# A change to a kernel

A Trainium2 kernel in Tile. Each change is traced through the code before it is run; then its result is given, and at the end why.

## The inputs

From the reference program:

~~~python
D_MODEL = 1024
BATCH = 1
SEQ = 1024
DEPTH = 1
LRU_WIDTH = D_MODEL
LRU_HEADS = 16
LRU_HEAD_DIM = LRU_WIDTH // LRU_HEADS
CONV_WIDTH = 4
LRU_C = 8.0
S5_WIDTH = D_MODEL // 2
S5_GROUP = 16
S5_GROUPS = S5_WIDTH // S5_GROUP
S5_STATE = 64
D_FF = 2816
EPS = 1e-6
N_MOD = 9
IN_COLS = 2 * LRU_WIDTH + S5_WIDTH + 2 * D_MODEL
kernel_name = 'hybrid_rglru_s5_macaron_adaln'
~~~

The reference program's inputs, by name, type and shape:

~~~text
x: float32 [1, 1024, 1024]
c: float32 [1, 1024]
mod_w: float32 [1, 1024, 9216]
mod_b: float32 [1, 9216]
norm1_g: float32 [1, 1024]
ffn1_w_up: float32 [1, 1024, 5632]
ffn1_w_down: float32 [1, 2816, 1024]
norm2_g: float32 [1, 1024]
w_in: float32 [1, 1024, 4608]
b_in: float32 [1, 4608]
conv_w: float32 [1, 4, 1024]
conv_b: float32 [1, 1024]
lru_w_r: float32 [1, 16, 64, 64]
lru_b_r: float32 [1, 1024]
lru_w_i: float32 [1, 16, 64, 64]
lru_b_i: float32 [1, 1024]
lru_lambda: float32 [1, 1024]
proj_a: float32 [1, 1024, 1024]
s5_a_re: float32 [1, 32, 64]
s5_a_im: float32 [1, 32, 64]
s5_log_dt: float32 [1, 32]
s5_b_re: float32 [1, 32, 64, 16]
s5_b_im: float32 [1, 32, 64, 16]
s5_c_re: float32 [1, 32, 16, 64]
s5_c_im: float32 [1, 32, 16, 64]
s5_d: float32 [1, 512]
glu_w: float32 [1, 512, 512]
glu_b: float32 [1, 512]
proj_b: float32 [1, 512, 1024]
w_out: float32 [1, 1024, 1024]
norm3_g: float32 [1, 1024]
ffn2_w_up: float32 [1, 1024, 5632]
ffn2_w_down: float32 [1, 2816, 1024]
final_g: float32 [1024]
~~~

## The kernel

This version passes the check below. Parts that the changes do not touch are left out, as marked.

~~~python
from bisect import bisect_left
from contextlib import ExitStack, contextmanager
from heapq import heappop, heappush
import concourse.bass as bass
import concourse.tile as tile
from concourse import mybir
from concourse._compat import with_exitstack
from concourse.masks import make_identity
F32 = mybir.dt.float32
F32R = mybir.dt.float32r
BF16 = mybir.dt.bfloat16
AF = mybir.ActivationFunctionType
ALU = mybir.AluOpType
P = 128
D = 1024
ND = D // P
S = 1024
H = 512
FF = 2816
NF = FF // P
EPS = 1e-6
# ... lines 22 to 27 stand in the diff
}
PARTS = (6, 6, 6, 4)
COLS = {}
_n = 0
for _name, _w in (
    ("norm1_g", 8), ("norm2_g", 8), ("norm3_g", 8), ("final_g", 8), ("mod_b", 72),
    ("b_in", 36), ("conv_w", 32), ("conv_b", 8), ("lru_b_r", 8), ("lru_b_i", 8),
    ("lru_lambda", 8), ("glu_b", 4), ("s5_d", 16), ("s5_a_re", 16), ("s5_a_im", 16),
# ... lines 36 to 40 left out
class Plan:
    ENGINES = {"vector": "DVE", "scalar": "ACT", "gpsimd": "POOL", "tensor": "PE", "sync": "SP"}
    LATENCY = {
        "vector": (127, 130), "scalar": (143, 130), "gpsimd": (102, 190), "tensor": (0, 120),
    }
    TABLES = {
        AF.Silu: "silu", AF.Sigmoid: "sigmoid", AF.Exp: "exp", AF.Tanh: "exp",
        AF.Sqrt: "sqrt", AF.Gelu_apprx_tanh: "gelu",
    }
    class Engine:
        def __init__(self, plan, name):
            self.plan, self.name = plan, name
        def __getattr__(self, method):
            return lambda *a, **k: self.plan.record(self.name, method, a, k)
    def __init__(self, nc, slots, pools):
        self.nc, self.slots, self.pools = nc, slots, pools
        self.ops = []
        self.tag, self.shape, self.home, self.tiles = {}, {}, {}, {}
        self.history, self.first = {}, {}
        self.open, self.early = None, 0
        for name in self.ENGINES:
            setattr(self, name, self.Engine(self, name))
    @contextmanager
    def group(self):
        self.open = []
        yield
        calls, self.open = self.open, None
        if calls:
            self.add(calls)
# ... lines 70 to 74 left out
    def record(self, engine, method, args, kwargs):
        call = (engine, method, args, kwargs)
        if self.open is None:
            self.add([call])
        else:
            self.open.append(call)
# ... lines 81 to 91 left out
    def add(self, calls):
        reads, writes = [], []
        for _, _, args, kwargs in calls:
            aps = [(i == 0, a) for i, a in enumerate(args)]
            aps += [(k == "accum_out", a) for k, a in kwargs.items()]
            for w, a in aps:
                if hasattr(a, "offset") and hasattr(a, "tensor"):
                    (writes if w else reads).append(self.span(a))
        n = len(self.ops)
# ... lines 101 to 105 left out
        for name, box in reads:
            ws, rs = self.history.setdefault(name, ([], []))
            deps.update(o for b, o in ws if hit(b, box))
            rs.append((box, n))
# ... lines 110 to 115 left out
        tiles = {name for name, _ in reads + writes if name in self.tag}
        deps.update(self.first.setdefault(t, n) for t in tiles)
        deps.discard(n)
        self.ops.append((calls, deps, tiles, n - self.early))
    def cost(self, call, table):
        engine, method, args, kwargs = call
        out = args[0]
        n = 1
        for s in out.shape[1:]:
            n *= s
        psum = any(
            getattr(a, "space", None) == bass.MemoryType.PSUM for a in args[1:]
        )
        if engine == "tensor":
            rhs = kwargs.get("rhs", args[1] if len(args) > 1 else None)
            return max(60.0, n * (1.7 if rhs.dtype == F32 else 0.421)), table
        if engine == "scalar":
            t = table
            if method == "activation":
                t = self.TABLES.get(args[2], table)
            return 95 + 0.84 * n + (60 if len(kwargs) else 0) + (1285 if t != table else 0), t
        if engine == "gpsimd":
            if method == "memset":
                return 45.0, table
            return 60 + n * (0.95 if method == "tensor_scalar" else 2.3), table
        rate = {
            "reciprocal": 6.3, "memset": 0.3, "tensor_copy": 0.55, "tensor_scalar": 0.78,
# ... lines 143 to 148 stand in the diff
        users = [[] for _ in ops]
        waits = [len(o[1]) for o in ops]
        left = {}
        for n, (_, deps, tiles, _) in enumerate(ops):
            for d in deps:
                users[d].append(n)
            for t in tiles:
                left[t] = left.get(t, 0) + 1
        needs = [[] for _ in ops]
        for t, n in self.first.items():
            needs[n].append(t)
        free = {g: list(range(b))[::-1] for g, b in self.slots.items()}
        queue = {g: sorted(n for t, n in self.first.items() if self.tag[t] == g) for g in free}
        ready = {e: [] for e in self.ENGINES}
        engine = [o[0][0][0] for o in ops]
        for n in range(n_ops):
            if not waits[n]:
                heappush(ready[engine[n]], (ops[n][3], n))
        busy = {e: False for e in self.ENGINES}
        table, dma_free, done = None, 0.0, 0
        events, order, now = [], [], 0.0
        def fits(n):
            want = {}
            for t in needs[n]:
                want[self.tag[t]] = want.get(self.tag[t], 0) + 1
            return all(
                len(free[g]) - k >= bisect_left(queue[g], n) for g, k in want.items()
            )
        while done < n_ops:
# ... lines 178 to 220 stand in the diff
            while events and events[0][0] <= now:
                _, _, e, n, kind = heappop(events)
                if kind == 0:
                    busy[e] = False
                    continue
                if kind == 2:
                    done += 1
                    for t in ops[n][2]:
                        left[t] -= 1
                        if not left[t]:
                            free[self.tag[t]].append(self.home[t][1])
                dma = ops[n][0][0][1] == "dma_start"
                for u in users[n]:
                    if (engine[u] == engine[n] and not dma) != (kind == 1):
                        continue
                    waits[u] -= 1
                    if not waits[u]:
                        heappush(ready[engine[u]], (ops[u][3], u))
        self.length = now
        return order
# ... lines 241 to 244 left out
    def issue(self, tc):
        with tc.manual_schedule():
            for n in self.order():
                calls, _, names, _ = self.ops[n]
                for t in names:
                    if self.first[t] == n:
                        home = self.home[t]
                        tag, shape, dt = self.tag[t], *self.shape[t]
                        self.tiles[t] = self.pools[tag].tile(
                            shape, dt, tag=f"{tag}{home[1]}", name=f"{t}_in", bufs=1
                        )
                for engine, method, args, kwargs in calls:
                    getattr(getattr(self.nc, engine), method)(
                        *map(self.place, args), **{k: self.place(v) for k, v in kwargs.items()}
                    )
class Layer:
    def __init__(self, ctx, tc, io):
        self.tc, self.io = tc, io
        self.uid = 0
        self.const = ctx.enter_context(tc.tile_pool(name="const", bufs=1))
        self.sp = ctx.enter_context(tc.tile_pool(name="act", bufs=1))
        self.pp = ctx.enter_context(
            tc.tile_pool(name="psum", bufs=1, space=bass.MemoryType.PSUM)
        )
        self.nc = Plan(
            tc.nc, {t: b for t, (b, _) in TAGS.items()},
            {t: self.pp if t == "ps" else self.sp for t in TAGS},
        )
        self.dp = ctx.enter_context(tc.tile_pool(name="dram", bufs=1, space=bass.MemoryType.DRAM))
    def name(self, s):
        self.uid += 1
        return f"{s}_{self.uid}"
    def new(self, tag, n=None, dt=F32):
        shape = [P, n or TAGS[tag][1]]
        t = self.nc.pools[tag].tile(shape, dt, tag=f"{tag}0", name=self.name(tag))
        self.nc.tag[t.name], self.nc.shape[t.name] = tag, (shape, dt)
        return t
    def act(self, dt=F32):
        return self.new("act", dt=dt)
    def tmp(self, dt=F32, n=H):
        return self.new("tmp", n, dt)
    def bank(self):
        return self.new("ps")
    def split_pair(self, src, n=H):
        t = self.new("mw", dt=F32R)
# ... lines 290 to 292 left out
    def con(self, s, shape, dt=F32):
        return self.const.tile(shape, dt, tag=s, name=s)
    def col(self, name, i, n=1):
        a, _ = COLS[name]
        return self.cols[:, a + i : a + i + n]
    def weight(self, src, n=1024):
        with self.nc.ahead(WEIGHTS_AHEAD):
            raw = self.new("wr")
            self.nc.sync.dma_start(raw[:, :n], src)
            return [self.split_weight(raw[:, c : min(c + 512, n)]) for c in range(0, n, 512)]
    def split_weight(self, raw, act=False):
        n = raw.shape[1]
        hi = self.new("wh", dt=F32R)[:, :n]
        lo = self.new("wl", dt=F32R)[:, :n]
# ... lines 307 to 322 left out
    def products(self, banks, w, c, xs, first, last, onto=False):
        hi, lo = w[c // 512]
        cols = slice(c % 512, c % 512 + P)
        with self.nc.group():
            for ps, x in zip(banks, xs):
                self.mm(ps, hi[:, cols], x[0], first, False, onto)
                self.mm(ps, hi[:, cols], x[1], False, False, onto)
            for ps, x in zip(banks, xs):
                self.mm(ps, lo[:, cols], x[0], False, last, onto)
    def split(self, src, into=None):
        hi, lo = into or (self.act(F32R), self.act(F32R))
        self.nc.scalar.activation(hi, src, AF.Copy)
        self.nc.vector.tensor_sub(lo, src, hi.bitcast(F32))
        return hi, lo
    def pair_weights(self, srcs):
        nc = self.nc
        n = srcs[0].shape[1] // 2
        with nc.ahead(WEIGHTS_AHEAD):
            a, b = self.new("wr"), self.new("wr")
            nc.sync.dma_start(a[:, : 2 * n], srcs[0])
            nc.sync.dma_start(b[:, : 2 * n], srcs[1])
            a1, a2, b1, b2 = a[:, :n], a[:, n : 2 * n], b[:, :n], b[:, n : 2 * n]
            w = {1: self.split_weight(a1, True)}
            s1 = self.new("re")[:, :n]
            nc.gpsimd.tensor_add(s1, b1, b2)
            nc.gpsimd.tensor_sub(b1, a1, b1)
            nc.gpsimd.tensor_sub(a1, s1, a1)
            w[6] = self.split_weight(a1, True)
            w[2] = self.split_weight(a2, True)
            nc.gpsimd.tensor_sub(a2, a2, a1)
            w[7] = self.split_weight(b1, True)
            w[5] = self.split_weight(s1, True)
            w[4] = self.split_weight(b2, True)
            w[3] = self.split_weight(a2, True)
            return {k: [v] for k, v in w.items()}
    def pair_operands(self, b11, b21, b12, b22, known):
        nc = self.nc
        xs = {k: [] for k in range(1, 8)}
        xs.update(known)
        for i, (p, q, r, s) in enumerate(zip(b11, b21, b12, b22)):
            t1, t2 = self.act(), self.act()
            nc.vector.tensor_sub(t1, r, p)
            nc.gpsimd.tensor_sub(t2, s, t1)
            nc.gpsimd.tensor_sub(r, s, r)
# ... lines 367 to 374 stand in the diff
        nc = self.nc
        def product(ps, k, onto=False):
            n = len(xs[k])
            for i in range(n):
                self.products([ps], w[k], i * P, [xs[k][i]], not onto and i == 0, i == n - 1, onto)
        a, b, c, d = (self.bank() for _ in range(4))
        s1, u2, s5 = self.tmp(), self.tmp(), self.tmp()
        product(a, 1)
        nc.scalar.activation(s1, a, AF.Copy)
        product(b, 6)
        nc.vector.tensor_add(u2, b, s1)
        product(a, 2, True)
        product(b, 7, True)
        nc.vector.tensor_add(s1, b, s1)
        product(c, 5)
        nc.scalar.activation(s5, c, AF.Copy)
        product(d, 4)
        nc.gpsimd.tensor_add(s5, s1, s5)
        nc.vector.tensor_sub(s1, s1, d)
        product(c, 3, True)
        nc.vector.tensor_add(u2, c, u2)
        return a, u2, s1, s5
    def modulation(self, i, d, tag="mw"):
        nc = self.nc
        raw = self.new(tag)
        nc.sync.dma_start(raw, self.io["mod_w"][i * 8 + d])
        m = self.mods[:, i * 8 + d : i * 8 + d + 1]
        nc.vector.scalar_tensor_tensor(
            self.tmp(BF16, D), raw, 1.0, self.cact, ALU.mult, ALU.mult, accum_out=m
        )
        nc.vector.tensor_add(m, m, self.col("mod_b", i * 8 + d))
        kind, l = i % 3, i // 3
        if kind == 1:
            g = self.gsc[:, l * 8 + d : l * 8 + d + 1]
            nc.vector.scalar_tensor_tensor(
                g, m, 1.0, self.col(f"norm{l + 1}_g", d), ALU.add, ALU.mult
# ... lines 411 to 413 left out
    def mod(self, i, d):
        return self.mods[:, i * 8 + d : i * 8 + d + 1]
    def square(self, st, x, d):
# ... lines 417 to 419 left out
        if st[0] is None:
            st[0] = sq
        else:
            acc = self.act()
            (nc.vector if d == ND - 1 else nc.gpsimd).tensor_add(acc, st[0], sq)
            st[0] = acc
    def rstd(self, st):
        nc = self.nc
        hi, lo = self.tmp(F32R), self.tmp(F32R)
# ... lines 429 to 434 left out
    def rstd_of(self, ps):
        nc = self.nc
        root = self.tmp()
        nc.scalar.activation(root, ps, AF.Sqrt, bias=self.eps, scale=1.0 / D)
# ... lines 439 to 441 left out
    def modulated(self, x, r, l, d):
        nc = self.nc
        t = self.tmp()
        nc.vector.scalar_tensor_tensor(
            t, x, self.gsc[:, l * 8 + d : l * 8 + d + 1], r, ALU.mult, ALU.mult
        )
        hi, lo = self.act(F32R), self.act(F32R)
        sh = self.mod(3 * l, d)
        nc.scalar.activation(hi, t, AF.Identity, bias=sh)
        nc.vector.scalar_tensor_tensor(lo, t, sh, hi.bitcast(F32), ALU.add, ALU.subtract)
        return hi, lo
    def modulate(self, x, r, l, d, pool=False):
        nc = self.nc
        nc.vector.scalar_tensor_tensor(
            x, x, self.gsc[:, l * 8 + d : l * 8 + d + 1], r, ALU.mult, ALU.mult
        )
        hi, lo = self.act(F32R), self.act(F32R)
        nc.scalar.activation(x, x, AF.Identity, bias=self.mod(3 * l, d))
        nc.scalar.activation(hi, x, AF.Copy)
        (nc.gpsimd if pool else nc.vector).tensor_sub(lo, x, hi.bitcast(F32))
        return hi, lo
    def gate(self, f, h, a, b, pa):
        nc = self.nc
        s = self.tmp() if pa else a
        nc.scalar.activation(s, a, AF.Silu)
        nc.vector.tensor_mul(s, s, b)
        nc.sync.dma_start(self.g_d[f][:, h * H : (h + 1) * H], s)
    def lead(self, srcs, u, done):
        ws = [self.weight(src) for src in srcs]
        banks = [self.bank() for _ in ws]
        for k in range(ND):
            for w, b in zip(ws, banks):
                self.products([b], w, k * P, [u[0][k]], k == 0, k == ND - 1)
        for i, b in enumerate(banks):
            done(0, i, b)
        for i, w in enumerate(ws):
            b = self.bank()
            for k in range(ND):
                self.products([b], w, k * P, [u[1][k]], k == 0, k == ND - 1)
            done(1, i, b)
    def up_first(self, w_up, u):
        held = {}
        def done(h, i, b):
            if i % 2 == 0:
                held[h, i] = b
            else:
                self.gate(i // 2, h, held[h, i - 1], b, True)
        self.lead([w_up[i] for i in range(4)], u, done)
    def tile_of(self, w, k_tiles, xs, c0=0, stride=P):
        b = [self.bank(), self.bank()]
        for k in range(k_tiles):
            c = c0 + k * stride
            self.products(b, w, c, [xs[0][k], xs[1][k]], k == 0, k == k_tiles - 1)
        return b
    def up(self, w_up, u, t, side):
        xs = self.pair_operands(
            t[0][:4], t[0][4:], t[1][:4], t[1][4:], {1: u[0][:4], 2: u[0][4:], 3: u[1][4:]}
        )
        for f in range(2, NF):
            c11, c12, c21, c22 = self.pair(self.pair_weights([w_up[2 * f], w_up[2 * f + 1]]), xs)
            self.gate(f, 0, c11, c21, True)
            self.gate(f, 1, c12, c22, False)
            side(f)
    def down(self, w_down, x, gain, on_x, side):
        nc = self.nc
        f0 = 0
        for n in PARTS:
            last = f0 + n == NF
            with nc.ahead(GATED_AHEAD):
                gs = []
                for k in range(f0, f0 + n):
                    g = []
                    for h in range(2):
                        t = self.act()
                        nc.sync.dma_start(t, self.g_d[k][:, h * H : (h + 1) * H])
                        g.append(self.split(t))
                    gs.append(g)
# ... lines 519 to 524 left out
            def load(d):
                return self.weight(w_down[d][:, f0 * P : (f0 + n) * P], n * P)
            if not last:
                for d in range(ND):
                    b = self.tile_of(load(d), n, [[g[h] for g in gs] for h in range(2)])
# ... lines 530 to 532 left out
            else:
                ws = []
                for h in range(2):
                    for d in range(ND):
# ... lines 537 to 543 left out
class Small:
    MAGIC = 12582912.0
    def __init__(self, L, t, n):
        self.nc = L.nc
        self.free = [t[:, k : k + n] for k in range(0, t.shape[1], n)]
    def new(self):
        return self.free.pop(0)
# ... lines 551 to 620 left out
    def cmul(self, a, b, out=None):
        re, im = out if out is not None else (self.new(), self.new())
# ... lines 623 to 639 left out
def s5_setup(L):
    nc = L.nc
    L.stv_d = L.dp.tile([8, P, 1024], F32, name="stv_d")
    L.sty_d = L.dp.tile([8, P, 1536], F32, name="sty_d")
    L.e_d = L.dp.tile([8, P, 1024], F32, name="e_d")
    L.decay = L.con("decay", [P, 16])
    L.ident = L.con("ident", [P, P])
    st = {}
    def params():
# ... lines 649 to 665 left out
        den, t2 = v.mul(a_re, a_re), v.mul(a_im, a_im)
        v.add(den, t2, out=den)
# ... lines 668 to 679 left out
        for _ in range(3):
            pw.append(v.cmul(pw[-1], lam))
# ... lines 682 to 684 left out
        for _ in range(2):
            yield
            re = L.act()
            tb = re.rearrange("p (c q a) -> p c q a", c=2, q=16)
            nc.vector.memset(tb[:, 0, :, 0:1], 1.0)
            nc.vector.memset(tb[:, 1, :, 0:1], 0.0)
            tm = L.tmp().rearrange("p (k q a) -> p k q a", k=2, q=16)
# ... lines 692 to 702 left out
            tabs.append(tb)
# ... lines 704 to 718 left out
        tm = L.tmp().rearrange("p (c q h) -> p c q h", c=2, q=16)
# ... lines 720 to 728 left out
    def blocks(out, t, src, q, signs):
# ... lines 730 to 732 left out
        tm = L.tmp().rearrange("p (k q j h) -> p k q j h", k=4, q=2, j=4)
# ... lines 734 to 748 left out
    def unit(n):
# ... lines 750 to 755 left out
        cb = L.new("cb")
# ... lines 757 to 765 left out
    def products(n):
        q = 2 * n
        z, y, cb = st.pop(n)
# ... lines 769 to 782 left out
        t = L.tmp()[:, :256]
# ... lines 784 to 793 left out
        for p in range(2):
            nc.vector.scalar_tensor_tensor(
                tv[:, p], L.ident, L.col("s5_d", q + p), tv[:, p], ALU.mult, ALU.add
            )
        nc.scalar.dma_start(L.sty_d[n][:, :1024], L.split_pair(y))
        nc.scalar.dma_start(L.sty_d[n][:, 1024:], L.split_pair(t, 256))
    def phases(n):
        q = 2 * n
        low, high = st["tabs"]
        e = L.new("mw")
        for o, (i, j), op in ((0, (0, 1), ALU.subtract), (1, (1, 0), ALU.add)):
            h, t = e[:, o * H : (o + 1) * H], L.tmp()
# ... lines 806 to 821 left out
def softplus_scales(L):
    v = Small(L, L.tmp(), 8)
    lam = L.col("lru_lambda", 0, 8)
# ... lines 825 to 828 left out
    inv = v.new()
    L.nc.vector.reciprocal(inv, den)
    z = v.mul(e, inv)
    z2 = v.mul(z, z)
    q = v.series([1.0 / i for i in (19, 17, 15, 13, 11, 9, 7, 5, 3)], z2)
    v.stt(q, 1.0, z, ALU.add, ALU.mult, out=q)
    v.ts(neg, 0.0, ALU.max, out=neg)
    sp = v.stt(q, 2.0, neg, ALU.mult, ALU.add)
    L.nsp, L.psp = L.con("nsp", [P, 8]), L.con("psp", [P, 8])
# ... lines 838 to 850 stand in the diff
    def mods(self, n):
        for _ in range(n):
            if self.pend:
                self.L.modulation(*self.pend.pop(0))
    def w_in(self, i):
        return self.L.weight(self.L.io["w_in"][i])
    def put_xb(self, m, h, ps):
        L, nc = self.L, self.nc
        t = L.tmp()
        nc.scalar.activation(
            t.rearrange("p (j c) -> p c j", j=4), ps.rearrange("p (c j) -> p c j", j=4),
            AF.Identity, bias=L.col("b_in", 16 + m),
# ... lines 863 to 866 left out
    def s5_load(self, n):
        L, nc = self.L, self.nc
        m, q = n // 2, (n % 2) * 2
        xs = L.act()
        for j in range(4):
            nc.sync.dma_start(
                xs[32 * j : 32 * j + 32].rearrange("p (q c) -> p q c", q=2),
                self.xb_d[m].rearrange("(q h) j c -> j h q c", q=4)[j, :, q : q + 2],
# ... lines 875 to 881 stand in the diff
    def constant(self, src, k):
        t = self.L.act(F32R)
        self.nc.sync.dma_start(t.bitcast(F32), src[:, k * 512 : k * 512 + 512])
        return t
    def s5_state(self, n):
        L, nc = self.L, self.nc
        x, w, er, ei = self.s5[n]
        vs = []
        for c in range(2):
# ... lines 891 to 895 left out
            vs.append(b)
        gs = []
        for (a, b), op in (((0, 1), ALU.add), ((1, 0), ALU.subtract)):
            g, t = L.act(), L.tmp()
            nc.vector.tensor_mul(g, vs[a], er)
            nc.vector.tensor_mul(t, vs[b], ei)
            nc.gpsimd.tensor_tensor(g, g, t, op)
            gs.append(g)
# ... lines 904 to 909 left out
        for (a, b), op in (((0, 1), ALU.subtract), ((1, 0), ALU.add)):
            f, t = L.tmp(), L.tmp()
            nc.gpsimd.tensor_mul(f, gs[a], er)
            nc.gpsimd.tensor_mul(t, gs[b], ei)
            o = L.tmp()
            ov = o.rearrange("p (q c) -> p q c", q=2)
            fv = f.rearrange("p (q c) -> p q c", q=2)
            tv = t.rearrange("p (q c) -> p q c", q=2)
# ... lines 918 to 924 stand in the diff
        L, nc = self.L, self.nc
        m, q = n // 2, (n % 2) * 2
        x, hs, wy, wt = self.s5.pop(n)
        b = L.bank()
        for p in range(2):
            cs = slice(p * 256, p * 256 + 256)
            for i, (w, k, v) in enumerate((
                (wt, p * P, x), (wy, p * P, hs[0]), (wy, (2 + p) * P, hs[1]),
# ... lines 933 to 936 left out
        y = L.tmp()
        nc.scalar.activation(y, b, AF.Gelu_apprx_tanh)
# ... lines 939 to 943 left out
    def glu(self):
        L, nc = self.L, self.nc
        ys, sp = [], [[], []]
        for k in range(4):
            t = [L.act(), L.act()]
            for g in range(2):
                nc.sync.dma_start(
                    t[g].rearrange("p (j c) -> p j c", j=2), self.y_d[k][:, 2 * g : 2 * g + 2]
                )
                sp[g].append(L.split(t[g]))
            ys.append(t)
        for n in range(4):
            b = L.tile_of(L.weight(L.io["glu_w"][n], 512), 4, sp)
            for g in range(2):
                s = L.tmp()
                nc.scalar.activation(s, b[g], AF.Sigmoid, bias=L.col("glu_b", n))
                nc.vector.tensor_mul(ys[n][g], ys[n][g], s)
        out = [[], []]
        for h in range(2):
            for n in range(4):
                hi, lo = L.act(F32R), L.act(F32R)
                hv = hi.rearrange("p (c j) -> p j c", j=4)
                lv = lo.rearrange("p (c j) -> p j c", j=4)
                hb = hi.bitcast(F32).rearrange("p (c j) -> p j c", j=4)
                for g in range(2):
                    js = slice(2 * g, 2 * g + 2)
                    src = ys[n][g].rearrange("p (j c) -> p j c", j=2)[:, :, h * P : h * P + P]
                    nc.scalar.activation(hv[:, js], src, AF.Copy)
                    nc.vector.tensor_sub(lv[:, js], src, hb[:, js])
                out[h].append((hi, lo))
        return out
    def conv(self, n, ps):
        L, nc = self.L, self.nc
        xa, xc = [], []
        for h in range(2):
            t = L.tmp()
            nc.scalar.activation(t, ps[h], AF.Identity, bias=L.col("b_in", n))
            xa.append(t)
        for h in range(2):
            t = L.act()
            nc.vector.tensor_scalar(
                t, xa[h], L.col("conv_w", 24 + n), L.col("conv_b", n), ALU.mult, ALU.add
            )
            for k in (1, 2, 3):
                w = L.col("conv_w", 8 * (3 - k) + n)
                nc.vector.scalar_tensor_tensor(
                    t[:, k:], xa[h][:, : H - k], w, t[:, k:], ALU.mult, ALU.add
                )
                if h:
                    nc.vector.scalar_tensor_tensor(
                        t[:, :k], xa[0][:, H - k :], w, t[:, :k], ALU.mult, ALU.add
                    )
            xc.append(t)
        self.lru[n] = [xc, [L.split(t) for t in xc]]
    def gates(self, n):
        L, nc = self.L, self.nc
        xc, xs = self.lru[n]
        w = L.side_weight(L.io["lru_w"][n], 256)
        out = []
        for g, bias in enumerate(("lru_b_r", "lru_b_i")):
            b = L.tile_of(w, 1, [[v] for v in xs], c0=g * P)
            ts = []
            for h in range(2):
                t = L.act()
                nc.scalar.activation(t, b[h], AF.Sigmoid, bias=L.col(bias, n))
                ts.append(t)
            out.append(ts)
        for h in range(2):
            nc.gpsimd.tensor_mul(out[1][h], out[1][h], xc[h])
        self.lru[n] = out
    def decay(self, n):
        L, nc = self.L, self.nc
        r, ix = self.lru[n]
        a = []
        for h in range(2):
# ... lines 1019 to 1021 left out
            a.append(t)
        for h in range(2):
            sq = L.tmp()
            nc.gpsimd.tensor_mul(sq, a[h], a[h])
            nc.vector.scalar_tensor_tensor(r[h], sq, 1.0, r[h], ALU.add, ALU.mult)
        self.lru[n] = (a, r, ix)
    def scan(self, n):
        L, nc = self.L, self.nc
        a, w, ix = self.lru.pop(n)
        for h in range(2):
            nc.scalar.activation(w[h], w[h], AF.Sqrt)
        for h in range(2):
            nc.gpsimd.tensor_mul(ix[h], ix[h], w[h])
# ... lines 1035 to 1041 stand in the diff
        L.lead([io["w_in"][16 + m] for m in range(4)], u, lambda h, m, b: self.put_xb(m, h, b))
        def s5(i):
            if 0 <= i - 2 < 8:
                self.s5_out(i - 2)
            if 0 <= i - 1 < 8:
                self.s5_state(i - 1)
            if i < 8:
                self.s5_load(i)
        def lru(i):
            if 0 <= i - 1 < 8:
                self.gates(i - 1)
            if i >= 2 and i % 2 == 0 and i <= 8:
# ... lines 1054 to 1107 stand in the diff
        x = [[], []]
        st = [[None], [None]]
        u3 = L.u3 = [[], []]
        def put(d, h, ps):
            r, t = self.load(self.x1_d, d, h), L.act()
            nc.vector.scalar_tensor_tensor(t, ps, L.mod(5, d), r, ALU.mult, ALU.add)
            x[h].append(t)
            nc.sync.dma_start(L.x2_d[d][:, h * H : (h + 1) * H], t)
            L.square(st[h], t, d)
            if d == ND - 1:
                s = L.rstd(st[h])
                for e in range(ND):
                    u3[h].append(L.modulate(x[h][e], s, 2, e))
        for d in range(4):
            b = L.tile_of(L.weight(io["w_out"][d]), ND, m)
            for h in range(2):
                put(d, h, b[h])
        ws = [L.weight(io["w_out"][d]) for d in range(4, 8)]
        for h in range(2):
            for d in range(4, 8):
                b = L.bank()
                for k in range(ND):
                    L.products(
                        [b], ws[d - 4], k * P, [m[h][k]], k == 0, k == ND - 1
                    )
# ... lines 1133 to 1143 stand in the diff
    nc = L.nc
    L.cols = L.con("cols", [P, NCOLS])
    L.mods = L.con("mods", [P, 72])
    L.gsc = L.con("gsc", [P, 24])
    L.ones = L.con("ones", [P, P], F32R)
    L.eps = L.con("eps", [P, 1])
    L.cact = L.con("cact", [P, D])
    nc.vector.memset(L.eps, EPS)
    nc.vector.memset(L.ones.bitcast(F32), 1.0)
    nc.scalar.dma_start(L.cact, io["c"].partition_broadcast(P))
    nc.scalar.dma_start(L.cols, io["cols"])
    x = [[], []]
    def load_x(h, d):
        t = L.act()
        nc.sync.dma_start(t, io["x"][d][:, h * H : (h + 1) * H])
        x[h].append(t)
    for d in range(ND):
# ... lines 1161 to 1164 left out
    w_up = io["ffn1_w_up"]
    banks = [[[L.bank() for j in range(2)] for f in range(2)] for h in range(2)]
    ws = [
        [[L.new(t, dt=F32R) for t in ("wh", "wl")] for _ in range(2)]
        for _ in range(4)
    ]
    def first_weights(k):
        c = slice(k * P, (k + 2) * P)
        o = slice(k % 4 * P, (k % 4 + 2) * P)
        raws = [L.act()[:, : 2 * P] for _ in range(4)]
# ... lines 1175 to 1182 left out
    for d in range(ND):
        sq = L.act()
        nc.scalar.activation(sq, x[0][d], AF.Square)
        L.mm(ps, L.ones.bitcast(F32), sq, d == 0, d == ND - 1)
    u = [[], []]
    def step(h, k):
        u[h].append(L.modulate(x[h][k], rs[h], 0, k, pool=h == 1))
        for f in range(2):
            for j in range(2):
                L.products(
                    [banks[h][f][j]], ws[2 * f + j], k * P, [u[h][k]],
                    k == 0, k == ND - 1,
# ... lines 1195 to 1198 left out
    for d in range(ND):
# ... lines 1200 to 1205 left out
    for d in range(ND):
        L.square(st, x[1][d], d)
    rs.append(L.rstd(st))
# ... lines 1209 to 1211 left out
    for k in range(2, ND):
# ... lines 1213 to 1218 left out
    g_d = [L.dp.tile([NF, P, S], F32, name=f"g_d{i}") for i in range(2)]
    x1_d = L.dp.tile([ND, P, S], F32, name="x1_d")
    L.x2_d = L.dp.tile([ND, P, S], F32, name="x2_d")
    L.g_d = g_d[0]
# ... lines 1223 to 1225 left out
    pend = [(i, d) for i in (2, 4, 3, 5, 7, 6, 8) for d in range(8)]
    jobs = s5_setup(L)
    def side(f):
        if pend:
            L.modulation(*pend.pop(0))
        if f == 2:
            softplus_scales(L)
        elif f > 2:
            next(jobs, None)
            next(jobs, None)
    st = [[None], [None]]
    u2 = [[], []]
    def on_x(d, h):
        L.square(st[h], x[h][d], d)
# ... lines 1240 to 1246 stand in the diff
        for d in range(ND):
            for h in range(2):
                t = L.act()
                nc.sync.dma_start(t, src[d][:, h * H : (h + 1) * H])
                x[h].append(t)
    reload(io["x"])
    L.down(io["ffn1_w_down"], x, 2, on_x, side)
    if stage == 1:
        for h in range(2):
            for d in range(ND):
# ... lines 1257 to 1266 stand in the diff
                nc.sync.dma_start(io["out"][d][:, h * H : (h + 1) * H], x[h][d])
        nc.issue(tc)
        return
    st3 = [[None], [None]]
    def on_out(d, h):
        L.square(st3[h], x[h][d], d)
        if d == ND - 1:
            r = L.rstd(st3[h])
            for e in range(ND):
                o = L.act()
                nc.vector.scalar_tensor_tensor(
                    o, x[h][e], L.col("final_g", e), r, ALU.mult, ALU.mult
                )
                nc.sync.dma_start(io["out"][e][:, h * H : (h + 1) * H], o)
    w_up = io["ffn2_w_up"]
    L.g_d = g_d[1]
# ... lines 1283 to 1286 left out
    L.down(io["ffn2_w_down"], x, 8, on_out, lambda f: None)
    nc.issue(tc)
def _lay_out(inputs):
# ... lines 1290 to 1293 left out
    def units(w):
        k, n = w.shape
# ... lines 1296 to 1303 left out
    def down(w):
        return np.ascontiguousarray(
            w.reshape(NF, P, ND, P).transpose(2, 1, 0, 3).reshape(ND, P, NF * P)
# ... lines 1307 to 1309 left out
    vec = {
        "norm1_g": cols(a["norm1_g"][0], 8), "norm2_g": cols(a["norm2_g"][0], 8),
        "norm3_g": cols(a["norm3_g"][0], 8), "final_g": cols(a["final_g"], 8),
        "mod_b": cols(a["mod_b"][0], 72), "b_in": cols(a["b_in"][0], 36),
# ... lines 1314 to 1320 left out
    lru = np.zeros((8, P, 2, P), np.float32)
    for g, n in enumerate(("lru_w_r", "lru_w_i")):
        w = a[n][0].reshape(8, 2, 64, 64)
        for k in range(2):
            lru[:, 64 * k : 64 * k + 64, g, 64 * k : 64 * k + 64] = w[:, k]
    lru = lru.reshape(8, P, 256)
# ... lines 1327 to 1335 left out
    out = {
        "x": np.ascontiguousarray(a["x"][0].T.reshape(ND, P, S)),
# ... lines 1338 to 1340 left out
        "w_in": units(a["w_in"][0]), "proj_a": units(a["proj_a"][0]),
        "w_out": units(a["w_out"][0]), "glu_w": units(a["glu_w"][0]),
        "proj_b": np.ascontiguousarray(
            a["proj_b"][0].reshape(4, P, 4, 256).transpose(2, 1, 0, 3).reshape(4, P, 1024)
        ),
        "lru_w": lru, "s5_bc": bc,
# ... lines 1347 to 1350 left out
def kernel(**inputs):
# ... lines 1352 to 1356 left out
    io = {
        k: nc.dram_tensor(f"in_{k}", v.shape, F32, kind="ExternalInput").ap()
        for k, v in arrays.items()
    }
    io["out"] = nc.dram_tensor("out", (ND, P, S), F32, kind="ExternalOutput").ap()
    with tile.TileContext(nc) as tc:
        hybrid_layer(tc, io)
    r = _run(nc, [{f"in_{k}": v for k, v in arrays.items()}], core_ids=[0])
    out = r.results[0]["out"]
    return np.ascontiguousarray(out.reshape(D, S).T).reshape(1, S, D)
~~~

## The check

Each version is built for the chip and then run in the instruction-level simulator with its race detector on. The run must end, and the outputs must be finite and agree with the reference within bounds. A version can fail by a data race, a semaphore race, a deadlock, NaN or inf, wrong values, a read of memory that it has not written, or a refusal by the build. The simulator fills memory that was never written with NaN and refuses most reads of bytes that still belong to an earlier tile. Tile gives a tile its slot at its first write; tiles of one tag take their slots in the order in which the code first writes them, while other ready work may be reordered; a deadlock over slots is found when the kernel is built.

## Change 1, to the kernel above

~~~diff
--- before.py
+++ after.py
@@ -22,6 +22,8 @@
 WEIGHTS_AHEAD = 200
 SIDE_AHEAD = 100
 GATED_AHEAD = 200
+SAME_TABLE = 100
+MGB_PAIRED = 0
 TAGS = {
     "act": (64, 512), "tmp": (7, 512), "wr": (4, 1024), "wh": (8, 512), "wl": (8, 512),
     "mw": (1, 1024), "re": (2, 512), "cb": (1, 128), "ps": (8, 512),
@@ -143,6 +145,9 @@
             "scalar_tensor_tensor": 1.15, "tensor_tensor_scan": 1.2,
         }.get(method, 1.05)
         return 65 + n * (max(rate, 1.05) if psum else rate), table
+    def switches(self, n, table):
+        _, method, args, _ = self.ops[n][0][0]
+        return method == "activation" and self.TABLES.get(args[2], table) != table
     def order(self):
         ops = self.ops
         n_ops = len(ops)
@@ -178,43 +183,56 @@
             for e in self.ENGINES:
                 if busy[e]:
                     continue
-                held = []
-                while ready[e]:
-                    item = heappop(ready[e])
-                    n = item[1]
+                held, item = [], None
+                while ready[e] and len(held) < 64:
+                    other = heappop(ready[e])
+                    n = other[1]
                     if needs[n] and not fits(n):
-                        held.append(item)
-                        if len(held) > 64:
+                        held.append(other)
+                        continue
+                    if item is None:
+                        item = other
+                        if e != "scalar" or not self.switches(n, table):
                             break
                         continue
-                    for t in needs[n]:
-                        g = self.tag[t]
-                        self.home[t] = g, free[g].pop()
-                        queue[g].pop(bisect_left(queue[g], n))
-                    calls = ops[n][0]
-                    order.append(n)
-                    busy[e] = True
-                    if calls[0][1] == "dma_start":
-                        size = 1
-                        for s in calls[0][2][0].shape:
-                            size *= s
-                        dma_free = max(dma_free, now + 1300) + 60 + size * 4 / 360
-                        end, seen = now + 60, dma_free + 900
-                    else:
-                        end = now
-                        for c in calls:
-                            ns, t = self.cost(c, table)
-                            if e == "scalar":
-                                table = t
-                            end += ns
-                        seen = end + self.LATENCY[e][1]
-                    heappush(events, (end, len(order), e, n, 0))
-                    if calls[0][1] != "dma_start":
-                        heappush(events, (end + self.LATENCY[e][0], len(order), e, n, 1))
-                    heappush(events, (seen, len(order), None, n, 2))
-                    break
-                for item in held:
-                    heappush(ready[e], item)
+                    if other[0] > item[0] + SAME_TABLE:
+                        held.append(other)
+                        break
+                    if not self.switches(n, table):
+                        held.append(item)
+                        item = other
+                        break
+                    held.append(other)
+                for other in held:
+                    heappush(ready[e], other)
+                if item is None:
+                    continue
+                n = item[1]
+                for t in needs[n]:
+                    g = self.tag[t]
+                    self.home[t] = g, free[g].pop()
+                    queue[g].pop(bisect_left(queue[g], n))
+                calls = ops[n][0]
+                order.append(n)
+                busy[e] = True
+                if calls[0][1] == "dma_start":
+                    size = 1
+                    for s in calls[0][2][0].shape:
+                        size *= s
+                    dma_free = max(dma_free, now + 1300) + 60 + size * 4 / 360
+                    end, seen = now + 60, dma_free + 900
+                else:
+                    end = now
+                    for c in calls:
+                        ns, t = self.cost(c, table)
+                        if e == "scalar":
+                            table = t
+                        end += ns
+                    seen = end + self.LATENCY[e][1]
+                heappush(events, (end, len(order), e, n, 0))
+                if calls[0][1] != "dma_start":
+                    heappush(events, (end + self.LATENCY[e][0], len(order), e, n, 1))
+                heappush(events, (seen, len(order), None, n, 2))
             if not events:
                 raise RuntimeError("no room for the tiles of any instruction that is ready")
             now = events[0][0]
@@ -367,8 +385,9 @@
             for k, t in ((1, p), (2, q), (3, s)):
                 if k not in known:
                     xs[k].append(self.split(t))
-            nc.gpsimd.tensor_sub(q, t2, q)
-            for k, t in ((6, t2), (7, r), (5, t1), (4, q)):
+            t4 = self.tmp() if i == len(b11) - 1 else q
+            nc.gpsimd.tensor_sub(t4, t2, q)
+            for k, t in ((6, t2), (7, r), (5, t1), (4, t4)):
                 xs[k].append(self.split(t))
         return xs
     def pair(self, w, xs):
@@ -838,13 +857,15 @@
     v.ts(sp, -8.0, ALU.mult, out=L.nsp)
     v.ts(sp, 8.0, ALU.mult, out=L.psp)
 class Mixer:
-    def __init__(self, L, u, x1_d, pend):
-        self.L, self.nc, self.u, self.x1_d, self.pend = L, L.nc, u, x1_d, pend
+    def __init__(self, L, u, t, x1_d, pend):
+        self.L, self.nc, self.u, self.t, self.x1_d, self.pend = L, L.nc, u, t, x1_d, pend
         dp = L.dp
         self.xb_d = dp.tile([4, P, 4, 256], F32, name="xb_d")
         self.y_d = dp.tile([4, P, 4, 256], F32, name="y_d")
-        self.h_d = dp.tile([8, P, S], F32, name="h_d")
+        self.ya_d = dp.tile([8, P, S], F32, name="ya_d")
+        self.ga_d = dp.tile([8, P, S], F32, name="ga_d")
         self.mga_d = dp.tile([8, P, S], F32, name="mga_d")
+        self.mgb_d = dp.tile([8, P, S], F32, name="mgb_d")
         self.q_d = dp.tile([8, P, S], F32, name="q_d")
         self.lru = {}
         self.s5 = {}
@@ -875,7 +896,7 @@
             )
         x = L.split(xs)
         w = [(self.constant(L.stv_d[n], 0), self.constant(L.stv_d[n], 1))]
-        er, ei = L.act(), L.act()
+        er, ei = L.new("re"), L.new("re")
         nc.sync.dma_start(er, L.e_d[n][:, :512])
         nc.sync.dma_start(ei, L.e_d[n][:, 512:])
         self.s5[n] = x, w, er, ei
@@ -918,7 +939,9 @@
             nc.gpsimd.memset(ov[:, :, 0:1], 0.0)
             nc.vector.tensor_tensor(ov[:, :, 1:], fv[:, :, :255], tv[:, :, :255], op)
             hs.append(L.split(o))
-        wy = [(self.constant(L.sty_d[n], 0), self.constant(L.sty_d[n], 1))]
+        t = L.new("mw", dt=F32R)
+        nc.sync.dma_start(t.bitcast(F32), L.sty_d[n][:, :1024])
+        wy = [(t[:, :512], t[:, 512:])]
         wt = self.constant(L.sty_d[n], 2)
         self.s5[n] = x, hs, wy, [(wt[:, :256], wt[:, 256:])]
     def s5_out(self, n):
@@ -1035,7 +1058,9 @@
             nc.vector.tensor_tensor_scan(
                 w[h], a[h], ix[h], 0.0 if h == 0 else w[0][:, H - 1 : H], ALU.mult, ALU.add
             )
-            nc.sync.dma_start(self.h_d[n][:, h * H : (h + 1) * H], w[h])
+            g = self.load(self.ga_d, n, h)
+            nc.gpsimd.tensor_mul(g, g, w[h])
+            nc.sync.dma_start(self.ya_d[n][:, h * H : (h + 1) * H], g)
     def run(self):
         L, nc, u = self.L, self.nc, self.u
         io = L.io
@@ -1054,54 +1079,52 @@
                 for f in (self.decay, self.scan):
                     for n in (i - 2, i - 1):
                         f(n)
-        for n in range(8):
-            b = L.tile_of(self.w_in(20 + n), ND, u)
+        t = self.t
+        xs = L.pair_operands(
+            t[0][:4], t[0][4:], t[1][:4], t[1][4:], {1: u[0][:4], 2: u[0][4:], 3: u[1][4:]}
+        )
+        for dst, i0, fn in (
+            (self.ga_d, 8, AF.Gelu_apprx_tanh), (self.mga_d, 20, AF.Sigmoid),
+            (self.mgb_d, 28, AF.Sigmoid),
+        ):
+            for n in range(0, 8 if i0 < 28 else MGB_PAIRED, 2):
+                i = i0 + n
+                c11, c12, c21, c22 = L.pair(
+                    L.pair_weights([io["w_in"][i], io["w_in"][i + 1]]), xs
+                )
+                for e, h, c in ((0, 0, c11), (1, 1, c22), (1, 0, c21), (0, 1, c12)):
+                    z = L.tmp() if (e, h) == (0, 0) else c
+                    nc.scalar.activation(z, c, fn, bias=L.col("b_in", i + e))
+                    nc.sync.dma_start(dst[n + e][:, h * H : (h + 1) * H], z)
+                self.mods(1)
+        for d in range(MGB_PAIRED, 8):
+            b = L.tile_of(self.w_in(28 + d), ND, u)
             for h in range(2):
                 t = L.act()
-                nc.scalar.activation(t, b[h], AF.Identity, bias=L.col("b_in", 20 + n))
-                nc.scalar.dma_start(self.mga_d[n][:, h * H : (h + 1) * H], t)
-            s5(n)
-            self.mods(1)
+                nc.scalar.activation(t, b[h], AF.Sigmoid, bias=L.col("b_in", 28 + d))
+                nc.sync.dma_start(self.mgb_d[d][:, h * H : (h + 1) * H], t)
+            s5(d - MGB_PAIRED)
         for n in range(8):
             self.conv(n, L.tile_of(self.w_in(n), ND, u))
-            if n < 3:
-                s5(8 + n)
+            s5(8 - MGB_PAIRED + n)
             lru(n)
-        yb = wp = None
+        yb = self.glu()
+        lru(8)
         for p in range(4):
+            wp = L.weight(io["proj_b"][p])
             for e in range(2):
                 d = 2 * p + e
-                b = L.tile_of(self.w_in(28 + d), ND, u)
-                lru(8 + d)
-                sg = []
-                for h in range(2):
-                    t = L.tmp()
-                    nc.scalar.activation(t, b[h], AF.Sigmoid, bias=L.col("b_in", 28 + d))
-                    sg.append(t)
-                if e == 0:
-                    if p == 0:
-                        yb = self.glu()
-                    wp = L.weight(io["proj_b"][p])
                 b = L.tile_of(wp, 4, yb, c0=e * P, stride=256)
                 for h in range(2):
-                    nc.vector.tensor_mul(sg[h], sg[h], b[h])
-                    nc.sync.dma_start(self.q_d[d][:, h * H : (h + 1) * H], sg[h])
-                self.mods(1)
-        ya = [[], []]
-        for n in range(8):
-            b = L.tile_of(self.w_in(8 + n), ND, u)
-            for h in range(2):
-                t, r = L.tmp(), self.load(self.h_d, n, h)
-                nc.scalar.activation(t, b[h], AF.Gelu_apprx_tanh, bias=L.col("b_in", 8 + n))
-                nc.vector.tensor_mul(t, t, r)
-                ya[h].append(L.split(t))
-            self.mods(2)
+                    r = self.load(self.mgb_d, d, h)
+                    nc.vector.tensor_mul(r, r, b[h])
+                    nc.sync.dma_start(self.q_d[d][:, h * H : (h + 1) * H], r)
+        ya = [[L.split(self.load(self.ya_d, n, h)) for n in range(8)] for h in range(2)]
         m = [[], []]
         for d in range(8):
             b = L.tile_of(L.weight(io["proj_a"][d]), ND, ya)
             for h in range(2):
                 t, r = self.load(self.mga_d, d, h), self.load(self.q_d, d, h)
-                nc.scalar.activation(t, t, AF.Sigmoid)
                 nc.vector.tensor_mul(t, t, b[h])
                 nc.gpsimd.tensor_add(t, t, r)
                 m[h].append(L.split(t))
@@ -1133,11 +1156,11 @@
                 put(d, h, b)
         return x
     def load(self, src, n, h):
-        t = self.L.new("re")
+        t = self.L.act()
         self.nc.sync.dma_start(t, src[n][:, h * H : (h + 1) * H])
         return t
-def mixer(L, u, x1_d, pend):
-    return Mixer(L, u, x1_d, pend).run()
+def mixer(L, u, t, x1_d, pend):
+    return Mixer(L, u, t, x1_d, pend).run()
 @with_exitstack
 def hybrid_layer(ctx: ExitStack, tc: tile.TileContext, io, stage=9):
     L = Layer(ctx, tc, io)
@@ -1240,7 +1263,8 @@
         if d == ND - 1:
             r = L.rstd(st[h])
             for e in range(ND):
-                u2[h].append(L.modulated(x[h][e], r, 1, e))
+                nc.scalar.dma_start(x1_d[e][:, h * H : (h + 1) * H], x[h][e])
+                u2[h].append(L.modulate(x[h][e], r, 1, e))
     L.up(w_up, u, x, side)
     x = [[], []]
     def reload(src):
@@ -1257,10 +1281,7 @@
                 nc.sync.dma_start(io["out"][d][:, h * H : (h + 1) * H], x[h][d])
         nc.issue(tc)
         return
-    for h in range(2):
-        for d in range(ND):
-            nc.scalar.dma_start(x1_d[d][:, h * H : (h + 1) * H], x[h][d])
-    t = mixer(L, u2, x1_d, pend)
+    t = mixer(L, u2, x, x1_d, pend)
     if stage == 2:
         for h in range(2):
             for d in range(ND):
~~~

### Trace

**Step 1. Inventory.**
- Constants: `SAME_TABLE = 100`, `MGB_PAIRED = 0`. No tag changes.
- `switches` and `order`: an ACT instruction may overtake one that needs another table.
- `pair_operands`: on the last trip `t4` is a "tmp" tile.
- `Mixer`: takes `t`. DRAM `h_d` goes; `ya_d`, `ga_d`, `mgb_d` come.
- `s5_load`: `er`, `ei` move from "act" to "re". `s5_state`: `wy` moves to the single "mw" slot.
- `scan`: multiplies by a tile loaded from `ga_d`.
- `run`: paired products for `w_in` 8..15 and 20..27, then `tile_of` for 28..35. Several `self.mods` calls go.
- `load`: "re" becomes "act".
- `on_x`: stores `x1_d`, then `modulate` in place.

**Step 2. The scheduler.** Can the new pick lose an instruction or break a dependency? Every popped entry is either `item` or in `held`, and `for other in held: heappush(ready[e], other)` restores the rest. On a swap `held.append(item)` keeps the first candidate. Only entries with `waits` at zero are in the heap, and a replacement has passed `not fits(n)` too. `switches` reads `args[2]` only for `activation`, where it is positional. No dependency is lost. If `item is None` the loop continues without marking the engine busy, as it should.

**Step 3. The in-place modulation.** Could `x1_d` receive the modulated value? The store reads `x[h][e]`, and `modulate` then writes the same tile; it is recorded later, so the planner's history and Tile both see a write after a read. `t` given to the mixer is then the value that `u` splits, which the identity in `pair_operands` needs. Columns `mod(3, e)` and the layer-1 gain were already read at this point by `modulated`.

**Step 4. "act" slots in `pair_operands`.** The tag has 64. `u` holds 32 and `t` 16, so 48. Each of trips 0..2 adds four splits (8 tiles) and frees p, q, r, s: 52, 56, 60. Trip 3: t1, t2 make 62; p and s go, 60; `t4` in "tmp" lets q go, 59. Splits of t2, r, t1 run 61→60, 62→61, 63→62; the last makes 64. It fits exactly. With q kept it would have needed 65, so the "tmp" line is what closes this.

During the pairs nothing needs "act": `pair` and the outputs use "ps" and "tmp", weights use "wr", "wh", "wl", "re", and `mods` uses "mw" and "tmp". The `mgb` loop's `L.act()` follows the last pair, when 32 tiles are released.

**Step 5. Pair outputs.** `return a, u2, s1, s5` gives c11, c12, c21, c22, where `gate` in `up` treats c21 as second unit, half 0, and c12 as first unit, half 1. The loop writes (1,1,c22), (1,0,c21), (0,1,c12), with bias `i + e`. Indices agree. The "tmp" count is three plus `z` per pair against seven slots; each is released by its store.

**Step 6. Later slots.** "re": `s5_state(i-1)` ends the use of `er`, `ei` before `s5_load(i)` takes two. At i = 8 there is no load, so the slots are free before `lru(0)`. "mw": `s5_out(i-2)` precedes `s5_state(i-1)` in `s5`, so one slot serves; no `mods` call is interleaved. `wy` reads columns up to 3·128+128 = 512 of each half, inside the 1024-wide tile.

In the `proj_a` loop `ya` is 32 and `m` grows by 4. At d = 7 it starts at 60; t, r make 62, hi, lo 64, and `ya` is released by the products of d = 7, which need no "act" slot. No cycle.

**Step 7. New DRAM names.** `ga_d[n + e]` for n = 0, 2, 4, 6 fills all eight before `scan` reads. `mgb_d` is filled for d = 0..7 since the loop starts at `MGB_PAIRED` = 0. `ya_d` 6 and 7 are written by `lru(8)`, before `ya` is loaded.

**Step 8. The removed `mods` calls.** Does every modulation column still get a writer? `pend` holds 7·8 = 56 jobs, the last eight being i = 8. `up` calls `side` for f = 2..21: 20 pops, 36 left. Before, `run` offered 8 + 8 + 16 = 32 more. Now the only call is `self.mods(1)` inside the paired loop. For i0 = 8 the range is 0, 2, 4, 6: four calls. For i0 = 20, four. For i0 = 28 it is `range(0, 0, 2)`: none. The total is 8.

So `down` must supply 28. Its calls to `side` are left out. One call per d in the three parts that are not last would give 24, which leaves 12 for a mixer that offers 8. Then (8, 4) to (8, 7) are never run before `L.down(io["ffn2_w_down"], x, 8, ...)`, unless the hidden `up` call pops them. With `MGB_PAIRED` = 8 the loop would offer 12.

**Step 9. What a shortfall does.** `L.mods` is a constant tile whose columns are written one by one by `accum_out=m`, and no memset of it is printed. An unwritten gain column holds the simulator's NaN, and the down projection multiplies by it into `x`, then the square, `rstd` and the output. Nothing would order or refuse this read, as the tile itself has earlier writers.

**Step 10. Weighing.** Scheduling, slots, indices and DRAM names close on printed lines; the tightest is the 64th "act" slot. The one place that does not close is the drain of `pend`: 20 + 8 printed pops against 56, where 32 in the mixer used to give room. The deciding count in `down` is unseen, so this is a probable fault rather than a certain one. The forecast leans to NaN from the last four gain columns of i = 8.

Verdict before the run: it produces NaN or inf (chance of passing: 45 in 100).

### Result

The version read memory that it had not written, or went out of bounds.

~~~text
RuntimeError: Attempt to read data for sbuf tensor mods_67 (id: 7) accessed memory that's uninitialized
~~~

## Trying a fix

Step 8 found it: `self.mods(1)` runs 8 times where the mixer used to offer 32 calls, so `pend` outlives its readers. The message refuses a read of unwritten bytes in `mods_67`; it names the tile, not its reader. A repair must offer the missing 24 before `put`.

~~~diff
--- before.py
+++ after.py
@@ -1129,4 +1129,5 @@
                 nc.gpsimd.tensor_add(t, t, r)
                 m[h].append(L.split(t))
+            self.mods(3)
         x = [[], []]
         st = [[None], [None]]
~~~

Eight trips of three add 24 pops, so the mixer offers 32 again, all before `put` reads columns of i = 5 to 7. The last `wy` has left the single "mw" slot in program order, and these jobs take only "mw" and "tmp", none of the 64 "act" slots, so a slot deadlock looks unlikely. The main risk is a second fault, in values or ordering, that the refused read hid. Chance of passing: 87 in 100.

The patched version passed the check.

The pass confirms that offering 32 pops in the mixer cures the shortfall; the patched version was not run on a chip. "A repair must offer the missing 24" is too strong: 24 restores the old count, but fewer suffice if the left-out `down` calls pop more than 4. "Before `put`" is too strict as well: `put` reads columns of i = 5 to 7, while those of i = 8 are the gain of the last `down` call, so on the printed lines their jobs could come later. It takes back the whole of the change's thinning of `mods` in `run`, since the offers number 32 again; the rest of the change stays. The loop over `proj_b`, where a call was deleted, was another place, which was not run.

## Why change 1 failed

The rule is the check's own: for most reads, the bytes that are read must have been written first, and a writer of other columns of the same tile does not count. Before the change 20 + 32 = 52 pops left only 4 of 56 to the left-out calls. With 8 in place of 32 they had to supply 28, and they did not. On a chip (not run) the column would hold a value that the kernel never wrote.

The trace in hindsight. The cause was reached, but the manner of failing was forecast wrongly: NaN was named, while the run stopped at the read itself. Step 8 decided it, and its counts hold on recount.

Step 9 is false in "Nothing would order or refuse this read, as the tile itself has earlier writers". The simulator refused exactly such a read, so earlier writes to other columns did not cover it.

Steps 8 to 10 rest on the left-out calls in `down`; the 24 given there is a guess. If `down` is the only other drain, the failure and the pass of the patched version bound its calls to 4 to 27, so 1 to 24 columns lacked a writer. They need not all belong to i = 8: a larger shortfall reaches i = 6 and 7, which the mixer's own `put` needs. A slot deadlock is found at the build, so the failing version, which reached the simulator, already had room for its "act" tiles. Its run ended at the read, so it is the pass of the patched version that settles the values and the scheduler's ordering, for the simulator.

To carry over. When a change removes or thins loops that also drain a work list, count the remaining calls, including ranges emptied by a constant, against the list's length, and find who reads the entries left over.
